# A change to a kernel

A Trainium2 kernel in Tile. Each change is traced through the code before it is run; then its result is given, and at the end why.

## The inputs

From the reference program:

~~~python
D_MODEL = 1024
BATCH = 1
SEQ = 256
DEPTH = 1
GRID_W = 64
N_MEM = 256
EPS = 1e-6
ATT_HEADS = 8
ATT_KV_HEADS = 2
ATT_HEAD_DIM = 64
ATT_WIDTH = ATT_HEADS * ATT_HEAD_DIM
KV_WIDTH = ATT_KV_HEADS * ATT_HEAD_DIM
ROPE_THETA = 10000.0
Q_BLOCK = 128
SGU_GROUPS = 4
SGU_WIDTH = 512
SGU_GROUP_CH = SGU_WIDTH // SGU_GROUPS
SGU_CHUNK = 128
IN_COLS = ATT_WIDTH + 2 * KV_WIDTH + 2 * SGU_WIDTH + 2 * D_MODEL
X_HEADS = 4
X_HEAD_DIM = 128
X_WIDTH = X_HEADS * X_HEAD_DIM
N_GROUPS = 4
EXPERTS_PER_GROUP = 4
N_EXPERTS = N_GROUPS * EXPERTS_PER_GROUP
TOP_K = 2
D_EXPERT = 512
DEPTH_2 = 2
N_MIXERS = 4
HEADS_PER_GROUP = 4
GROUP_WIDTH = D_MODEL // N_MIXERS
HD = GROUP_WIDTH // HEADS_PER_GROUP
MIX_WIDTH = N_MIXERS * GROUP_WIDTH
NSA_HEADS = HEADS_PER_GROUP
NSA_CMP_LEN = 32
NSA_CMP_STRIDE = 16
NSA_CMP_HIDDEN = 4 * HD
NSA_SEL_LEN = 64
NSA_TOPK = 16
NSA_WINDOW = 512
DIFF_HEADS = HEADS_PER_GROUP
DIFF_QK_DIM = HD // 2
DIFF_V_DIM = HD
GLA_HEADS = HEADS_PER_GROUP
HG_DK = HD
def setup_inputs(seed=0):
    out = dict(first_inputs(seed))
    for name, value in second_inputs(seed + 1).items():
        if name != "x":
            out[name + "_2"] = value
    return out
def setup_inputs(seed=0):
    import zlib
    import numpy as np
    out = dict(_drawn_inputs(seed))
    spreads = {}
    factors = {'nsa_qk_gain_2': 3.591,
     'diff_qk_gain_2': 3.562,
     'gla_norm_2': 2.947,
     'hgrn_norm_2': 3.634,
     'ple_norm_2': 19.249,
     'diff_lambda_2': 2.776,
     'diff_norm_2': 4.055}
    for name, (base, spread) in spreads.items():
        noise = np.random.default_rng([zlib.crc32(name.encode()), seed]).standard_normal(out[name].shape)
        drawn = base * np.exp(spread * noise) if base else spread * noise
        out[name] = __import__('jax').numpy.asarray(drawn.astype(out[name].dtype))
    for name, factor in factors.items():
        out[name] = (out[name] * factor).astype(out[name].dtype)
    return out
~~~

## The kernel

This version passes the check below. Parts that the changes do not touch are left out, as marked.

~~~python
import math
from contextlib import ExitStack, contextmanager
from functools import partial
from types import SimpleNamespace
import numpy as np
import concourse.bass as bass
import concourse.tile as tile
from concourse import mybir
from concourse._compat import with_exitstack
F32 = mybir.dt.float32
F32R = mybir.dt.float32r
BF16 = mybir.dt.bfloat16
I32 = mybir.dt.int32
U32 = mybir.dt.uint32
AF = mybir.ActivationFunctionType
ALU = mybir.AluOpType
AX = mybir.AxisListType
PSUM = bass.MemoryType.PSUM
S = 256
D = 1024
NEG = -1e30
EPS = 1e-6
def _cols(w, width):
    k, n = w.shape
    return w.reshape(k // 128, 128, n // width, width).transpose(2, 1, 0, 3)
def _rows(w, rows):
    k, n = w.shape
    return w.reshape(k // (128 * rows), rows, 128, n).transpose(0, 2, 1, 3)
def _gcol(g):
    return g.reshape(-1, 128).T
def _constants():
    f = np.float32
# ... lines 33 to 39 stand in the diff
    c["uincl"] = (r[:, None] <= r[None, :]).astype(f)
    c["causal"] = np.where(r[None, :] <= r[:, None], f(0), f(NEG))
    c["slots"] = np.broadcast_to(np.arange(128, dtype=f) - 1000, (128, 128))
    c["lower"] = np.broadcast_to(np.tri(8, k=-1, dtype=f).reshape(1, 64), (128, 64))
    for lv in (1, 2, 4, 8, 16):
        same = (r[:, None] // (2 * lv)) == (r[None, :] // (2 * lv))
        m = same & ((r[:, None] // lv) % 2 == 0) & ((r[None, :] // lv) % 2 == 1)
        c[f"lev{lv}"] = m.astype(f)[:, (r // lv) % 2 == 1]
    rows = S // 64
    row_ids = np.repeat(np.arange(rows), 64).astype(f)
    col_ids = np.tile(np.arange(64), rows).astype(f)
    inv = (f(10000.0) ** (-np.arange(16, dtype=f) / f(16))).astype(f)
    ang = np.concatenate([row_ids[:, None] * inv, col_ids[:, None] * inv], -1).astype(f)
    cc, ss = np.cos(ang), np.sin(ang)
    c["cos"] = np.repeat(cc, 2, 1).reshape(2, 128, 64).transpose(1, 0, 2).reshape(128, 128)
    sg = np.stack([-ss, ss], -1).reshape(S, 64)
    c["sin"] = sg.reshape(2, 128, 64).transpose(1, 0, 2).reshape(128, 128)
    n = np.arange(15)
    ok = (n[None, :] * 16 + 31) <= np.arange(S)[:, None]
    okp = np.zeros((2, 128, 16), f)
    okp[:, :, :15] = ok.reshape(2, 128, 15)
    c["cmpok"] = okp.transpose(1, 0, 2).reshape(128, 32)
    bb = np.full((2, 128, 16), NEG, f)
    bb[:, :, :15] = np.where(ok, f(0), f(NEG)).reshape(2, 128, 15)
    c["cmpbias"] = bb.transpose(1, 0, 2).reshape(128, 32)
    return c
_CONSTS = _constants()
_COFF = {}
_n = 0
for _k, _v in _CONSTS.items():
    _COFF[_k] = (_n, _v.shape[1])
    _n += _v.shape[1]
_CW = _n
_ROWS1 = [("g_q", 64), ("g_k", 64), ("ln_g", 512), ("ln_b", 512), ("b_s", 512), ("b_rg", 4), ("b_re", 16)]
_ROWS2 = [("b_gate", 128), ("lambda", 128)]
_IN2 = [256, 64, 64, 64, 64, 64, 64, 12, 256, 256, 256, 128, 128, 256, 16, 256, 256, 256, 256, 256]
def _offs(spec):
    o, n = {}, 0
    for k, w in spec:
        o[k] = (n, w)
        n += w
    return o, n
_R1, _R1W = _offs(_ROWS1)
_R2, _R2W = _offs(_ROWS2)
_ORDER1 = (
    "mn ck0 ck1 cv0 cv1 xn q0 q1 q2 tb ro v0 v1 ln u0 u1 tq h0 h1 g0 h2 h3 g1 h4 h5 g2 h6 h7 g3 s0 s1 "
    "g4 g5 g6 g7 m0 m1 m2 m3 m4 m5 m6 m7 a0 a1 a2 a3 b0 b1 b2 b3 cn cq0 ch0 ch1 cq1 ch2 ch3 ce0 ce1")
_ORDER2 = (
    "si di0 di1 gi nr sn ga dn s0 qk lq su l s1 s2 l64 c0 l32 dv l16 s3 d0 lv0 d1 d2 og0 c1 l8 l4 lv1 l2 og1 "
    "c2 l1 d3 l128 do c3 l0 m0 m1 lo m2 a0 e0 m3 a1 a2 b0 e1 b1 a3 e2 b2 e3 b3")
# ... lines 90 to 92 left out
_QPERM = np.concatenate([np.arange(h * 64, h * 64 + 64) for p in range(4) for h in (p, p + 4)])
def _layout(i):
    a = {}
    cat = np.concatenate
    a["x"] = i["x"].reshape(2, 128, D).transpose(1, 0, 2)
    a["mem"] = i["mem"].reshape(2, 128, D).transpose(1, 0, 2)
    a["consts"] = cat([np.asarray(v, np.float32) for v in _CONSTS.values()], 1)
# ... lines 100 to 107 left out
    q, k, v, su, sv, ga, gb = np.split(w, [512, 640, 768, 1280, 1792, 2816], axis=1)
# ... lines 109 to 117 left out
    gu = np.stack([i["w_gate"][0], i["w_up"][0]], 1).reshape(16, 2, 2, 4, 128, 512)
    a["w_gu1"] = gu.transpose(0, 1, 2, 4, 3, 5)
    a["w_d1"] = i["w_down"][0].reshape(16, 4, 128, 2, 512).transpose(0, 3, 2, 1, 4)
    for l in range(2):
        off = np.cumsum([0] + _IN2)
# ... lines 123 to 132 left out
        a[f"gc_{l}"] = np.stack([np.tile(g[0], 2), np.tile(g[2], 2), np.tile(g[3], 2), np.tile(g[1], 2),
                                 np.tile(dg[0], 4), np.tile(dg[1], 4)], 1)
        a[f"norms_{l}"] = cat([np.tile(i["diff_norm_2"][l], 4), np.tile(i["gla_norm_2"][l], 4),
                               np.tile(i["hgrn_norm_2"][l], 4)]).reshape(1, -1)
# ... lines 137 to 146 left out
    gu = np.stack([i["moe_w_gate_2"][0], i["moe_w_up_2"][0]], 1).reshape(8, 2, 2, 4, 128, 7, 512)
    a["w_gu2"] = gu.transpose(0, 5, 1, 2, 4, 3, 6)
    a["w_d2"] = i["moe_w_down_2"][0].reshape(8, 7, 2, 2, 128, D).transpose(0, 1, 2, 4, 3, 5)
    a["lb"] = i["hgrn_lb_logits_2"].reshape(1, 512)
    return {k: np.ascontiguousarray(v) for k, v in a.items()}
# ... lines 152 to 158 left out
class _Tiles:
    def __init__(self, early, first, rest):
        self.early, self.first, self.rest = early, first, rest
    def tile(self, shape, dt, name, tag=None, **k):
        return (self.first if (tag or name) in self.early else self.rest).tile(shape, dt, name=name, tag=tag or name, **k)
class _Prog:
    def __init__(self, ctx, tc, io, dump):
        self.tc, self.nc, self.io, self.dump_to = tc, tc.nc, io, dump
# ... lines 167 to 175 left out
        self.sp = None
# ... lines 177 to 180 left out
        self.psC = _Banks(*ones)
# ... lines 182 to 185 left out
        self.ident = self.c("ident")
# ... lines 187 to 189 left out
        self.side = []
# ... lines 191 to 196 left out
        self.mm_ins = None
# ... lines 198 to 201 left out
    def phase(self, name, hl, raw=0, early=(), whole=False, **counts):
        self.counts = counts
        with ExitStack() as ctx:
            pool = lambda n, bufs: ctx.enter_context(self.tc.tile_pool(name=name + n, bufs=bufs))
            first, dead = self.raws, early and pool("_e", 2)
            if raw:
                self.raws = [pool("_r", raw)] * raw + first
# ... lines 209 to 215 left out
            self.raws, self.hl = first, self.hls
        self.sp = None
    def c(self, name):
        o, w = _COFF[name]
        return self.consts[:, o:o + w]
# ... lines 221 to 224 left out
        return self.sp.tile([128, 2048], dt, name=name, tag="t8", bufs=self.counts["t8"])
# ... lines 226 to 228 left out
        return self.sp.tile(shape, dt, name=name, tag=tag, bufs=self.counts[tag])
    def bank(self, pool, name):
        return pool.take(name)
# ... lines 232 to 242 left out
    def load_halves(self, ap):
        ap = ap.rearrange("p k c -> p (k c)")
        pool = self.raws[self.turn_of % len(self.raws)]
        if pool is not self.hls[0] or self.turn_of == len(self.raws) and self.once:
            w = self.load(ap)
            return w[:, :1024], w[:, 1024:]
        self.turn_of += 1
        w = [pool.tile([128, 1024], F32R, name=n).bitcast(F32) for n in ("wh", "wl")]
        for i in range(2):
            self.nc.sync.dma_start(w[i], ap[:, i * 1024:(i + 1) * 1024])
        return w
    def load_ahead(self, *aps):
        for ap in aps:
            w = self.base.tile([128, 2048], F32, name="raw")
            self.nc.sync.dma_start(w[:, :ap.shape[1]], ap)
            self.ahead.append(w)
    def split(self, src):
# ... lines 260 to 265 left out
        hi = nc.scalar.copy(wh, src)
        lo = nc.vector.tensor_tensor(wl, src, wh.bitcast(F32), op=ALU.subtract)
# ... lines 268 to 279 left out
    def behind(self, ins, last):
        for i, to in zip(ins, last):
# ... lines 282 to 285 left out
    def mm3(self, out, lhs, rhs, first, last):
        nc = self.nc
        nc.tensor.matmul(out, lhs[0], rhs[1], start=first, stop=False)
        nc.tensor.matmul(out, lhs[1], rhs[0], start=False, stop=False)
        self.mm_ins = nc.tensor.matmul(out, lhs[0], rhs[0], start=False, stop=last)
    def warm(self, n):
        ps = self.bank(self.psC, "ps_w")
        for _ in range(n):
            ins = self.nc.tensor.matmul(ps, self.still, self.still[:, None, :].to_broadcast([128, 4, 128]), start=True, stop=True)
            self.behind((ins,), (self.mm_ins,))
# ... lines 296 to 316 left out
    def zero(self, t, to=0.0):
# ... lines 318 to 329 left out
    def scale_by(self, x, rs):
        nc = self.nc
        xs = self.t8("xs").rearrange("p (t d) -> p t d", t=2)
        for c in range(2):
            sl = slice(c * 512, (c + 1) * 512)
            for t in range(2):
                nc.vector.tensor_scalar(xs[:, t, sl], x[:, t, sl], rs[:, t:t + 1], None, op0=ALU.mult)
        return xs
# ... lines 338 to 355 left out
    def split_evac(self, hi, lo, src, scale=None):
        nc = self.nc
        if scale is None:
            return nc.scalar.copy(hi, src), nc.vector.tensor_tensor(lo, src, hi.bitcast(F32), op=ALU.subtract)
        return (nc.scalar.activation(hi, src, AF.Identity, scale=scale),
                nc.vector.scalar_tensor_tensor(lo, src, scale, hi.bitcast(F32), op0=ALU.mult, op1=ALU.subtract))
    def transposed(self, xs, gain, pool=None, tag="t8"):
# ... lines 363 to 365 left out
        for k2 in range(4):
            ps = self.bank(pool, "ps_tr").rearrange("p (k t) -> p k t", k=2)
            for k in range(2):
                for t in range(2):
                    nc.tensor.transpose(ps[:, k, t * 128:(t + 1) * 128],
                                        xs[:, t, (2 * k2 + k) * 128:(2 * k2 + k + 1) * 128], self.ident)
            for k in range(2):
                kk = 2 * k2 + k
                ins = self.split_evac(hi[:, kk], lo[:, kk], ps[:, k], gain[:, kk:kk + 1])
        self.gates, self.tr_ins = [()] * 2 + [ins] * 8, ins
        return hi, lo
    def part_out(self, w, ps, xt, k0, n, g, first, last):
        nc = self.nc
        for t in range(2):
            for k in range(n):
                self.mm3(ps[:, t], [a[:, k0 + k, t * 128:(t + 1) * 128] for a in xt],
                         [a[:, k * 256:(k + 1) * 256] for a in w], first and k + t == 0, last and t == 1 and k + 1 == n)
        if last:
            xs = self.x[:, :, g * 256:(g + 1) * 256]
            nc.vector.tensor_tensor(xs, xs, ps, op=ALU.add)
            self.squares(g, 4)
    def turned(self, src, name, pool):
        ps = self.bank(pool, name).rearrange("p (c t) -> p c t", c=2)
        for c in range(2):
            for t in range(2):
                self.nc.tensor.transpose(ps[:, c, t * 128:(t + 1) * 128], src(c, t), self.ident)
        return ps
    def attend(self, sc):
# ... lines 394 to 403 left out
        ps = self.turned(lambda c, t: pr[:, t, c * 128:(c + 1) * 128], "ps_p", self.psS)
        p_t = self.sp.tile([128, 2, 256], F32, name="p_t", bufs=4)
        nc.scalar.copy(p_t, ps)
        return p_t
    def mixer1(self):
        nc, io = self.nc, self.io
# ... lines 410 to 431 left out
        def cross_k(g):
            if g == 0:
                v.ck_t = self.t4("ck_t", [128, 4, 256])
            nc.scalar.copy(v.ck_t[:, 2 * g:2 * g + 2], cols_of(v.mt, io["w_ckv"][g], "ps_ck"))
        def cross_v(g):
            if g == 0:
                v.cv = self.t4("cv", [128, 2, 512])
            nc.scalar.copy(v.cv[:, :, g * 256:(g + 1) * 256], rows_of(v.mt, io["w_ckv"][2 + g], "ps_cv"))
# ... lines 440 to 455 left out
        def qkv(g):
# ... lines 457 to 459 left out
            if g < 2:
                nc.scalar.copy(v.qk[:, :, g * 256:(g + 1) * 256], ps)
            else:
                nc.scalar.copy(v.qk[:, :, 512:640], ps[:, :, :128])
                nc.scalar.copy(v.v, ps[:, :, 128:])
# ... lines 465 to 511 left out
        def turn_qk():
# ... lines 513 to 516 left out
            for t in range(2):
                nc.tensor.transpose(ps[:, t * 128:(t + 1) * 128], qk[:, t, 512:640], self.ident)
# ... lines 519 to 523 left out
        def head(h):
# ... lines 525 to 535 left out
            for k in range(2):
                for i, a in enumerate((v.p_t, p_t)):
                    sl = slice(64 * i, 64 * i + 64)
                    nc.tensor.matmul(o[sl], v.v[:, k, sl], a[:, k], start=k == 0, stop=k == 1)
            self.split_evac(v.ot[0][:, p], v.ot[1][:, p], o)
        def unit_mix(g2):
# ... lines 542 to 555 left out
            sl = slice(2 * g2, 2 * g2 + 2)
            nc.vector.tensor_tensor(tmp, tmp, v.u_t[:, sl], op=ALU.mult)
            self.split_evac(v.st[0][:, sl], v.st[1][:, sl], tmp)
# ... lines 559 to 578 left out
        def out(g, i):
            if i == 0:
# ... lines 581 to 583 left out
                v.out.append((w, self.bank(self.psA, "ps_r").rearrange("p (t c) -> p t c", t=2)))
# ... lines 585 to 594 left out
        def cross_head(h):
# ... lines 596 to 602 left out
            self.split_evac(v.ot[0][:, h], v.ot[1][:, h], o)
        def cross_out(i):
# ... lines 605 to 607 left out
            for g in range(2):
                w = self.split(v.wc[g][:, i * 1024:(i + 1) * 1024])
                for t in range(2):
# ... lines 611 to 613 left out
                    if i == 1:
                        xs = self.x[:, t, g * 512:(g + 1) * 512]
                        nc.vector.tensor_tensor(xs, xs, v.pc[g][t], op=ALU.add)
                        self.squares(g, 2, (t,))
        steps = dict(mn=mem_norm, xn=norm, ln=unit_norm, tb=tables, ro=rotate, tq=turn_qk, cn=cross_norm)
        def many(name, n, f):
            for i in range(n):
                steps[f"{name}{i}"] = partial(f, i)
# ... lines 622 to 629 left out
    def load_consts(self):
        nc, io = self.nc, self.io
        o, w = _COFF["ident"]
        nc.sync.dma_start(self.ident, io["consts"][:, o:o + w])
        nc.sync.dma_start(self.gcols, io["gcols"].rearrange("p (n k) -> p n k", k=8))
    def load_x(self):
        nc, io = self.nc, self.io
        nc.sync.dma_start(self.x, io["x"])
        o, w = _COFF["ident"]
# ... lines 639 to 657 left out
    def fill(self, n=1):
        for _ in range(n):
            if self.side:
                self.side.pop(0)()
    def before(self, v):
# ... lines 663 to 668 left out
        nc.vector.tensor_tensor(eq, other, own, op=ALU.is_equal)
# ... lines 670 to 692 left out
    def ranks(self, mask, n):
        nc = self.nc
        ps = self.bank(self.psC, "ps_rk")[:, :2 * n].rearrange("p (t n) -> p t n", t=2)
        before = self.c("before").bitcast(BF16)
# ... lines 697 to 699 left out
        rk = self.small("ranks", 2, n)
        nc.vector.scalar_tensor_tensor(rk, mask, -1000.0, ps, op0=ALU.mult, op1=ALU.add)
        return rk
    def split_rows(self, rs):
# ... lines 704 to 706 left out
        for t in range(2):
            for c in range(2):
                sl = slice(c * 512, (c + 1) * 512)
# ... lines 710 to 712 left out
        def low(t, c, last=None):
            sl = slice(c * 512, (c + 1) * 512)
            ins = nc.vector.scalar_tensor_tensor(l[:, t, sl], self.x[:, t, sl], rs[:, t:t + 1], h[:, t, sl].bitcast(F32),
                                                 op0=ALU.mult, op1=ALU.subtract)
            self.behind((ins,), (last,))
# ... lines 718 to 722 left out
    def overflow_flag(self, mask, n, rows):
        nc = self.nc
        ps = self.bank(self.psC, "ps_ct")[:, :n]
        for t in range(2):
            nc.tensor.matmul(ps, self.c("before").bitcast(BF16)[:, 128:], mask[:, t], start=t == 0, stop=t == 1)
        m = self.small("cnt", 1)
        nc.vector.tensor_reduce(m, ps, axis=AX.X, op=ALU.max)
# ... lines 730 to 732 left out
    def overflow(self, flag, parts, gain, comb, rk, n, rows, nf, gu, down):
        nc, tc = self.nc, self.tc
        over = self.small("over", 2, n)
        nc.vector.scalar_tensor_tensor(over, rk, rows - 1000.5, comb, op0=ALU.is_gt, op1=ALU.mult)
        some = nc.values_load(flag[0:1, 0:1])
        raws, self.raws, ahead, self.ahead = self.raws, [r for r in self.raws if r not in (self.base, self.hls[0])], self.ahead, []
        with tc.If(some > 0):
            idr = self.sp.tile([128, 128], F32R, name="idr", bufs=1)
            nc.vector.tensor_copy(idr, self.ident)
            xt = self.t8("xo").rearrange("p (k t) -> p k t", k=8)
            for k in range(8):
                ps = self.bank(self.psC, "ps_xo")[:, :256]
                for t in range(2):
                    for h in range(2):
                        nc.tensor.matmul(ps[:, t * 128:(t + 1) * 128], parts[h][:, t, k * 128:(k + 1) * 128], idr,
# ... lines 748 to 752 left out
            with tc.For_i(0, n, 1) as e:
# ... lines 754 to 756 left out
                for f in range(nf):
                    acc = []
                    for a, pool in ((0, self.psB), (1, self.psC)):
                        self.turn_of = 0
                        w = [self.load(gu(e, f, a, c)).rearrange("p (k c) -> p k c", k=4) for c in range(2)]
# ... lines 762 to 766 left out
                        acc.append(pss)
                    ht = self.t8("hto")[:, :1024].rearrange("p (k t) -> p k t", k=4)
                    for m in range(2):
                        sl = slice(2 * m, 2 * m + 2)
                        nc.scalar.activation(ht[:, sl], acc[0][m], AF.Silu)
                        nc.vector.tensor_tensor(ht[:, sl], ht[:, sl], acc[1][m], op=ALU.mult)
                    for c in range(2):
                        w = self.load(down(e, f, c))
                        for q, k, h, r in self.down_parts(w, nf, c):
                            for t in range(2):
                                nc.tensor.matmul(y[2 * t + h], ht[:, k, t * 128:(t + 1) * 128], r,
                                                 start=f == 0 and k == 0, stop=f == nf - 1 and k == 3)
                for t in range(2):
                    for c in range(2):
                        xo = self.x[:, t, c * 512:(c + 1) * 512]
                        nc.vector.scalar_tensor_tensor(xo, y[2 * t + c], oc[:, t:t + 1], xo, op0=ALU.mult, op1=ALU.add)
            for c in range(2):
                self.squares(c, 2)
        self.raws, self.ahead = raws, ahead
    def down_parts(self, w, nf, c):
        for q in range(4):
            part = w[:, q * 512:(q + 1) * 512]
            yield (q, q, c, part) if nf == 1 else (q, 2 * c + q // 2, q % 2, part)
    def moe1(self):
        nc, io = self.nc, self.io
        gain = self.gcols[:, 3]
        rs = self.rstd_x()
        self.once = [self.t8("x_t")]
        ps = self.logits(gain, self.w_r[0], 20, self.once[0])
        lg = self.small("lg", 2, 20)
        for t in range(2):
            nc.vector.scalar_tensor_tensor(lg[:, t], ps[:, t], rs[:, t:t + 1], self.b_r, op0=ALU.mult, op1=ALU.add)
        parts, low, rows = self.split_rows(rs)
        low(0, 0), low(0, 1)
        r = self.before(lg.rearrange("p t (s n) -> p (t s) n", n=4)).rearrange("p (t s) n -> p t s n", t=2)
        sh = [128, 2, 4, 4]
        sel = self.small("sel", 2, 4)
        selb = sel[:, :, :, None].to_broadcast(sh)
        mask = self.sp.tile([128, 2, 16], BF16, name="mask", bufs=1)
        groups = lambda a: a.rearrange("p t (g e) -> p t g e", g=4)
        nc.vector.tensor_scalar(sel, r[:, :, 0], 0.5, None, op0=ALU.is_lt)
        for t in range(2):
            ins = nc.vector.scalar_tensor_tensor(groups(mask)[:, t], r[:, t, 1:], 1.5, selb[:, t], op0=ALU.is_lt, op1=ALU.mult)
        low(1, 0, ins)
        rk = self.ranks(mask, 16)
        full, es, m4 = self.small("full", 2, 4, 4), self.small("es", 2, 4), self.small("m4", 2, 4)
        for a, o in ((groups(lg[:, :, 4:]), es), (groups(mask), m4)):
            nc.vector.tensor_tensor(full, a, selb, op=ALU.mult)
            nc.vector.tensor_reduce(o, full.rearrange("p t g e -> p t e g"), axis=AX.X, op=ALU.add)
        gv = self.shares("grp_s", self.exps("grp", lg[:, :, :4], 4), 4)
        w4 = self.top2(es, 4, m4)
        nc.vector.tensor_tensor(w4, w4, gv[:, :, None].to_broadcast([128, 2, 4]), op=ALU.mult)
        comb = self.small("comb", 2, 16)
# ... lines 820 to 913 stand in the diff
                nc.vector.tensor_tensor(xs, xs, y[2 * t + c], op=ALU.add)
                self.squares(c, 2, (t,))
        w = io["w_in2_0"].rearrange("g p k c -> g p (k c)")
        self.load_ahead(io["g_final"].broadcast_to([128, D]), w[3], w[4], w[5])
        self.overflow(flag, parts, gain, comb, rk, 16, 64, 1,
                      lambda e, f, a, c: io["w_gu1"][bass.ds(e, 1), a, c].rearrange("o p k c -> (o p) (k c)"),
                      lambda e, f, c: io["w_d1"][bass.ds(e, 1), c].rearrange("o p k c -> (o p) (k c)"))
        self.dump("x3", self.x)
    def norm2(self, l, gain):
        nc = self.nc
        if not self.first_norm:
            self.warm(16)
            return self.transposed(self.rms_x(), gain)
        self.first_norm, x = False, self.x
        self.warm(16)
        g = self.load(self.io["g_final"].broadcast_to([128, D]), D)
        ss = self.sum_x()
        rs, rq = (self.sp.tile([128, 2], F32, name="rs") for _ in range(2))
        self.rsqrt(rs, ss, 1.0 / D, EPS, 2)
        for c in range(2):
            for t in range(2):
                sl = slice(c * 512, (c + 1) * 512)
                nc.vector.tensor_tensor(x[:, t, sl], x[:, t, sl], g[:, sl], op=ALU.mult)
                nc.scalar.activation(self.junk[:, :512], x[:, t, sl], AF.Square, accum_out=self.ss[:, t, c:c + 1])
        su = self.sp.tile([128, 2], F32, name="ss")
        nc.vector.tensor_reduce(su, self.ss[:, :, :2], axis=AX.X, op=ALU.add)
        nc.vector.tensor_tensor(rq, rs, rs, op=ALU.mult)
        nc.vector.tensor_tensor(su, su, rq, op=ALU.mult)
        self.rsqrt(rq, su, 1.0 / D, EPS, 2)
        nc.vector.tensor_tensor(rq, rq, rs, op=ALU.mult)
        xs = self.scale_by(x, rq)
        xt = self.transposed(xs, gain)
        for c in range(2):
            for t in range(2):
                sl = slice(c * 512, (c + 1) * 512)
                nc.gpsimd.tensor_scalar(x[:, t, sl], x[:, t, sl], rs[:, t:t + 1], None, op0=ALU.mult)
        return xt
    def head_rstd(self, name, x, d, pool=True):
        nc = self.nc
        n = x.shape[2]
        r = self.sp.tile([128, 2, n // d], F32, name=name, bufs=1)
        for t in range(2):
            sq = self.sp.tile([128, 512], F32, name="hsq", tag="pr", bufs=3)
            nc.scalar.activation(sq[:, :n], x[:, t], AF.Square)
            nc.vector.tensor_reduce(r[:, t], sq[:, :n].rearrange("p (h d) -> p h d", d=d), axis=AX.X, op=ALU.add)
        f = r.rearrange("p t h -> p (t h)")
        self.rsqrt(f, f, 1.0 / d, EPS, 2 * n // d, pool)
        return r
    def mixer2(self, l):
        nc, io = self.nc, self.io
# ... lines 964 to 992 left out
        turned = partial(self.turned, pool=self.psS)
# ... lines 994 to 1001 left out
        def sparse_in():
            v.qn, v.vsw = self.tn("qn", "qn", [128, 2, 384]), one("vsw", 2, 128)
            nc.scalar.copy(v.qn[:, :, :256], rows_of(3, "ps_nq"))
            ps = rows_of(4, "ps_nk")
            nc.scalar.copy(v.qn[:, :, 256:], ps[:, :, :128])
            nc.scalar.copy(v.vsw, ps[:, :, 128:])
# ... lines 1008 to 1023 left out
        def sparse(h):
            pt = self.sparse_head(v.q_t, v.k_t, v.ng, h)
            if h % 2 == 0:
                v.pt = pt
                return
            vs = [[v.vsw[:, :, b * 64:(b + 1) * 64]] * 2 for b in range(2)]
            nc.scalar.copy(o_s[:, h // 2], self.pair_out((v.pt, pt), vs))
        def diff_in(g):
            if g == 0:
                v.dqk = self.tn("f4", "dqk", [128, 2, 512])
            nc.scalar.copy(v.dqk[:, :, g * 256:(g + 1) * 256], rows_of(5 + g, "ps_dqk"))
        def diff_norm():
# ... lines 1036 to 1040 left out
            for g, o in enumerate((v.dq_t, v.dk_t)):
                ps = turned(lambda c, t: dqk[:, t, g * 256 + c * 128:g * 256 + (c + 1) * 128], "ps_dt")
                nc.scalar.activation(o, ps, AF.Identity, scale=gc[:, 5:6] if g else gq[:, 1:2])
        def diff_v():
            v.dv = one("dv", 2, 256)
            nc.scalar.copy(v.dv, rows_of(7, "ps_dv"))
        def diff(h):
            if h == 0:
                v.diff = self.diff_head(l, v.dq_t, v.dk_t, row("lambda"))
            pt = v.diff(h)
            if h % 2 == 0:
                v.pd = pt
                return
            vs = [v.dv[:, :, n * 64:(n + 1) * 64] for n in (h - 1, h)]
            nc.scalar.copy(v.od[:, h // 2], self.pair_out((v.pd, pt), (vs, vs)))
        def narrow():
# ... lines 1057 to 1062 left out
            for j in range(2):
                nc.vector.tensor_copy(v.k2[:64, j], ps[64 * j:64 * j + 64, 0])
                nc.scalar.copy(v.k2[64:, j, :255], ps[64 * j:64 * j + 64, 0, 1:])
            v.sm = self.sp.tile([28, 256], F32, name="sm", bufs=1)
            nc.vector.tensor_copy(v.sm, ps[:28, 1])
        def gate_in():
            v.zz = self.tn("g3", "zz", [128, 2, 384])
            nc.scalar.copy(v.zz[:, :, :256], rows_of(0, "ps_rf"))
        def gates():
# ... lines 1072 to 1077 left out
            for t in range(2):
                nc.tensor.transpose(ps2[:, t * 32:t * 32 + 28], v.sm[:, t * 128:(t + 1) * 128], self.ident[:28, :28])
# ... lines 1080 to 1117 left out
        def linear_qk():
# ... lines 1119 to 1121 left out
            nc.scalar.copy(v.kt[:, 2], ps[:, 1])
        def linear_q():
            nc.scalar.copy(v.qt[:, :2], cols_of(2, "ps_rq"))
        def sums():
            b = one("gb", 3, 256)
            ps = self.bank(self.psL, "ps_kh").rearrange("p (c t) -> p c t", c=2)
            for c in range(2):
                for t in range(2):
                    nc.tensor.transpose(ps[:, c, t * 128:(t + 1) * 128], v.kh[:, t, c * 128:(c + 1) * 128], self.ident)
            nc.scalar.copy(v.kt[:, :2], ps)
            for c0, c1 in ((0, 2), (2, 3)):
# ... lines 1133 to 1137 left out
                nc.scalar.copy(b[:, c0:c1], ps[:, :c1 - c0])
            v.level = self.linear_attention(v.qt, v.kt, b)
        def linear_v(g):
            if g == 0:
                v.vv = self.tn("f4", "vv", [128, 2, 512])
            nc.scalar.copy(v.vv[:, :, g * 256:(g + 1) * 256], rows_of(8 + g, "ps_vv"))
# ... lines 1144 to 1172 left out
        def to_mix(c2):
# ... lines 1174 to 1181 left out
            sl = slice(2 * c2, 2 * c2 + 2)
            self.split_evac(v.mix[0][:, sl], v.mix[1][:, sl], ps)
        def out(g, m):
# ... lines 1185 to 1188 left out
            w, bank, parts, n = v.out[g]
            if m // 2 not in parts:
                parts[m // 2] = self.split(w[:, m // 2 * 1024:(m // 2 + 1) * 1024])
            self.part_out([a[:, m % 2 * 512:] for a in parts[m // 2]], bank, v.mix, 2 * m, 4 if m == 2 else 2, g, n == 0, n == 2)
# ... lines 1193 to 1195 left out
        for n in range(4):
            steps[f"s{n}"], steps[f"d{n}"] = partial(sparse, n), partial(diff, n)
            steps[f"c{n}"], steps[f"m{n}"] = partial(compress, n), partial(to_mix, n)
            steps[f"a{n}"], steps[f"e{n}"], steps[f"b{n}"] = (partial(out, n, m) for m in range(3))
        for n in range(2):
            steps[f"di{n}"], steps[f"lv{n}"], steps[f"og{n}"] = partial(diff_in, n), partial(linear_v, n), partial(out_gate, n)
# ... lines 1202 to 1208 left out
    def linear_attention(self, qt, kt, b):
# ... lines 1210 to 1212 left out
        for _ in range(2):
# ... lines 1214 to 1219 left out
            zs.append((zg, zh))
            xk.append(x)
        def fill_z(z, e, lv, first=False):
            sl = slice(0, lv) if first else slice(lv, 2 * lv)
# ... lines 1224 to 1227 left out
            for h in range(4):
                p = slice(32 * h, 32 * h + 32)
# ... lines 1230 to 1234 left out
            for h in range(2):
                p = slice(64 * h, 64 * h + 64)
# ... lines 1237 to 1241 left out
        def scores(x, z, i):
            js = slice(i * 128, i * 128 + 128)
# ... lines 1244 to 1248 left out
        turn = [0]
        def level(lv, vv=None, out=None):
            if lv is None:
                for par in range(2):
                    z = zs[par]
                    fill_z(z, None, 1, par == 0)
                    for i in range(2):
                        nc.vector.tensor_tensor(at[:, :, 2 * i, par::2], scores(kt, z, i),
                                                self.ident[:, None, par::2].to_broadcast([128, 8, 64]), op=ALU.mult)
                return
            if lv == 0:
                for c in range(2):
# ... lines 1261 to 1266 left out
                    nc.scalar.copy(out[:, 2 * c:2 * c + 2], ps)
                return
            z, x = zs[turn[0] % 2], xk[turn[0] % 2]
            turn[0] += 1
# ... lines 1271 to 1283 left out
            if lv == 128:
                ps = self.bank(self.psL, "ps_lg").rearrange("p (h t) -> p h t", h=4)
                nc.tensor.matmul(ps, x[:, 2, :128], z[0].rearrange("p h i t -> p h (i t)"), start=True, stop=True)
                nc.scalar.copy(at[:, :4, 1], ps)
# ... lines 1288 to 1291 left out
                nc.scalar.copy(at[:, 4:, 1], ps)
# ... lines 1293 to 1296 left out
            for i in range(2):
                ps = scores(x, z, i).rearrange("p h (n s) -> p h n s", s=lv)
                if lv >= 32:
                    for n in range(64 // lv):
                        r = slice(2 * n * lv, 2 * n * lv + lv)
                        nc.scalar.copy(at[r, :, 2 * i, (2 * n + 1) * lv:(2 * n + 2) * lv], ps[r, :, n])
# ... lines 1303 to 1306 left out
    def compressed(self, l, k2, pos, cw2, gc, q_t, ng, out):
        nc, io = self.nc, self.io
        ps = self.bank(self.psD, "ps_ch").rearrange("p (j c) -> p j c", j=2)
# ... lines 1310 to 1322 left out
        nc.scalar.copy(hid, ps)
# ... lines 1324 to 1326 left out
        ps = self.bank(self.psD, "ps_cht")[:, :128].rearrange("p (j c n) -> p j c n", j=2, c=2)
# ... lines 1328 to 1338 left out
        ps = self.bank(self.psD, "ps_cc")
# ... lines 1340 to 1345 left out
        for h in range(4):
            nc.scalar.copy(vc[32 * h:32 * h + 32, h], ps[32 * h:32 * h + 32, 64:128])
# ... lines 1348 to 1356 left out
        ps = self.bank(self.psD, "ps_kct")
        nc.tensor.transpose(ps[:, :15], kc.rearrange("p a d -> p (a d)"), self.ident[:15, :15])
        for a in range(2):
            r = slice(64 * a, 64 * a + 64)
# ... lines 1361 to 1364 left out
        ps = self.bank(self.psD, "ps_cs")[:, :128].rearrange("p (t h n) -> p t h n", t=2, h=4)
# ... lines 1366 to 1383 left out
        ps = self.bank(self.psD, "ps_pc")
        for t in range(2):
            nc.tensor.transpose(ps[:, t * 128:(t + 1) * 128], pc[:, t].rearrange("p h n -> p (h n)"), self.ident)
        pct = self.sp.tile([128, 256], F32, name="pct", bufs=1)
        nc.scalar.copy(pct, ps[:, :256])
        ps = self.bank(self.psD, "ps_co").rearrange("p (c t) -> p c t", c=2)
        for c in range(2):
            nc.tensor.matmul(ps[:, c], vc[:, 2 * c:2 * c + 2].rearrange("p h d -> p (h d)"), pct, start=True, stop=True)
        nc.vector.tensor_tensor(out, out, ps, op=ALU.add)
# ... lines 1393 to 1401 left out
    def sparse_head(self, q_t, k_t, ng, h):
        nc = self.nc
        c, hp = h // 2, slice(64 * (h % 2), 64 * (h % 2) + 64)
        causal = self.c("causal")[:, None, :].to_broadcast([128, 2, 128])
        pts = self.sp.tile([128, 2, 3, 128], F32, name="npt", tag="pt", bufs=3)
# ... lines 1407 to 1409 left out
        for t in range(2):
# ... lines 1411 to 1418 left out
            prs.append(pr)
# ... lines 1420 to 1425 left out
        for br in range(2):
            ps = self.bank(self.psS, "ps_np").rearrange("p (n t) -> p n t", n=4)
            for n, (t, k) in enumerate(((0, 0), (1, 0), (1, 1))):
                nc.tensor.transpose(ps[:, n], prs[t][:, br, k * 128:(k + 1) * 128], self.ident)
            nc.scalar.copy(pts[:, br], ps[:, :3])
        return pts
    def diff_head(self, l, q_t, k_t, lam):
# ... lines 1433 to 1443 left out
        def head(h):
# ... lines 1445 to 1447 left out
            for c in range(2):
                g = 2 * h + c
                u, r = g // 4, slice(32 * (g % 4), 32 * (g % 4) + 32)
# ... lines 1451 to 1457 left out
                for t in range(2):
                    sl = slice(t * 128, t * 128 + 128 * (t + 1))
# ... lines 1460 to 1462 left out
                prs.append(pr)
            nc.vector.reciprocal(sm, sm)
            nc.vector.tensor_scalar(sm[:, 2:], sm[:, 2:], nlam, None, op0=ALU.mult)
            pts = self.sp.tile([128, 2, 3, 128], F32, name="dpt", tag="pt", bufs=3)
            for c in range(2):
# ... lines 1468 to 1471 left out
                for n in range(3):
                    nc.tensor.transpose(ps[:, n], p[:, n * 128:(n + 1) * 128], self.ident)
                nc.scalar.copy(pts[:, c], ps[:, :3])
            return pts
        return head
    def ple_rows(self, l):
        nc, io = self.nc, self.io
# ... lines 1479 to 1482 left out
        for t in range(2):
            for c in range(2):
# ... lines 1485 to 1488 left out
                nc.scalar.copy(pp[:, t, c * 512:(c + 1) * 512], ps)
        return pp
    def ple(self, l, pp=None):
        nc, io = self.nc, self.io
        if l == 0:
            self.warm(16)
        xs = self.rms_x()
        pp = pp or self.ple_rows(l)
        xt = self.transposed(xs, self.gcols[:, 6 + 3 * l])
        for g in range(4):
# ... lines 1499 to 1502 left out
            sl = slice(g * 256, (g + 1) * 256)
# ... lines 1504 to 1512 left out
    def ffn(self):
        nc, io = self.nc, self.io
        xs = self.rms_x()
        pp = self.ple_rows(0)
        xt = self.transposed(xs, self.gcols[:, 5])
        y = [self.bank(self.psA, "ps_fy") for _ in range(4)]
        for j in range(14):
# ... lines 1520 to 1523 left out
            for m in range(2):
# ... lines 1525 to 1528 left out
                nc.scalar.activation(sg, ps[:, 0], AF.Silu)
                nc.vector.tensor_tensor(sg, sg, ps[:, 1], op=ALU.mult)
                nc.scalar.copy(hh[:, m], sg)
# ... lines 1532 to 1538 left out
        for t in range(2):
            for c in range(2):
                xs = self.x[:, t, c * 512:(c + 1) * 512]
                nc.vector.tensor_tensor(xs, xs, y[2 * t + c], op=ALU.add)
# ... lines 1543 to 1545 left out
    def moe2(self):
        nc, io = self.nc, self.io
# ... lines 1548 to 1550 left out
        ps = self.logits(gain, self.w_r[1], 8, self.once[1])
        lg = self.small("lg", 2, 8)
        nc.vector.tensor_tensor(lg, ps, rs[:, :, None].to_broadcast([128, 2, 8]), op=ALU.mult)
        parts, low, rows = self.split_rows(rs)
# ... lines 1555 to 1558 left out
        rk = self.ranks(mask, 8)
        comb = self.top2(lg, 8, mask)
        st = {}
        def places(g):
            oh = self.sp.tile([128, 2, 2, 128], F32R, name="oh", bufs=1)
            ins = nc.vector.tensor_tensor(oh, self.c("slots")[:, None, None, :].to_broadcast([128, 2, 2, 128]),
                                    rk[:, :, 2 * g:2 * g + 2, None].to_broadcast([128, 2, 2, 128]), op=ALU.is_equal)
            if g:
                self.behind((ins,), self.last_ev[1:])
            st["oh", g] = oh
            st["xe", g] = [self.t8("xe" + n, F32R).rearrange("p (k s) -> p k s", k=8) for n in "hl"]
            return ins
        def gather(g, k):
            oh, xe = st["oh", g], st["xe", g]
            ps = self.bank(self.psC if g else self.psG, "ps_ga")[:, :256]
            for n, (t, h) in enumerate((t, h) for t in range(2) for h in range(2)):
                nc.tensor.matmul(ps, parts[h][:, t, k * 128:(k + 1) * 128], oh[:, t].rearrange("p e s -> p (e s)"),
                                 start=n == 0, stop=n == 3)
            return self.split_evac(xe[0][:, k], xe[1][:, k], ps, gain[:, k:k + 1])
        def turn(e):
            ps = self.bank(self.psC, "ps_oh")
            for t in range(2):
                nc.tensor.transpose(ps[:, t * 128:(t + 1) * 128], st["oh", e // 2][:, t, e % 2].bitcast(F32), self.ident)
            oht = self.sp.tile([128, 256], F32R, name="oht", bufs=1)
            nc.scalar.copy(oht, ps[:, :256])
            st["oht", e] = oht
        def up(e, f):
            xe = st["xe", e // 2]
            es = slice(e % 2 * 128, e % 2 * 128 + 128)
            gu = []
            for a in range(2):
                ps = self.bank(self.psA, "ps_gu")
                for c in range(2):
                    w = self.weights(io["w_gu2"][e, f, a, c], 4)
                    for k in range(4):
                        self.mm3(ps, [p[:, 4 * c + k, es] for p in xe], w(k), c + k == 0,
                                 c == 1 and k == 3)
                    if 2 * a + c == 1:
                        turn_h(7 * e + f - 1)
                    self.fill()
                gu.append(ps)
            h = self.sp.tile([128, 512], F32, name="he", bufs=1)
            nc.scalar.activation(h, gu[0], AF.Silu)
            nc.vector.tensor_tensor(h, h, gu[1], op=ALU.mult)
            st["h", e, f] = h
        def turn_h(n):
# ... lines 1605 to 1607 left out
            ps = self.bank(self.psC, "ps_ht")
            for k in range(4):
                nc.tensor.transpose(ps[:, k * 128:(k + 1) * 128], h[:, k * 128:(k + 1) * 128], self.ident)
            ht = [self.sp.tile([128, 4, 128], F32R, name="ht" + n) for n in "hl"]
            self.split_evac(ht[0].rearrange("p k s -> p (k s)"), ht[1].rearrange("p k s -> p (k s)"), ps)
            st["ht", n] = ht
        def down(e, f):
            if f == 0:
                st["yd", e] = [self.bank(self.psB, "ps_yd") for _ in range(2)]
            yd, ht = st["yd", e], st["ht", 7 * e + f]
            for c in range(2):
                w = self.weights(io["w_d2"][e, f, c], 2)
                for k in range(2):
                    for n in range(2):
                        self.mm3(yd[n], [p[:, 2 * c + k] for p in ht], w(k, n * 512, (n + 1) * 512),
                                 f + c + k == 0, f == 6 and c + k == 2)
            if f == 6:
                st["o", e] = []
                for c in range(2):
                    o = [self.sp.tile([128, 512], F32R, name="oe" + n, tag="oe", bufs=3) for n in "hl"]
                    self.split_evac(o[0], o[1], yd[c])
                    st["o", e].append(o)
        def scatter(e, c, t):
            ps = self.bank(self.psC, "ps_sc")
            for n in range(2):
                self.mm_ins = nc.tensor.matmul(ps, st["oht", e][:, t * 128:(t + 1) * 128], st["o", e][c][n], start=n == 0, stop=n == 1)
            xo = self.x[:, t, c * 512:(c + 1) * 512]
            add = nc.vector.scalar_tensor_tensor(xo, ps, comb[:, t, e:e + 1], xo, op0=ALU.mult, op1=ALU.add)
            if e == 7:
                st["last"] = self.squares(c, 2, (t,)), add
        self.gate_splits(rows, low(1, 1, places(0)), [gather(0, k) for k in range(8)])
        flag = self.overflow_flag(mask, 8, 128)
        for n in range(57):
            e, f = divmod(n, 7)
            if n < 56:
                if f == 2:
                    self.side.append(partial(turn, e))
                if e % 2 == 1 and e < 7 and f == 3:
                    places(e // 2 + 1)
                    self.side += [partial(gather, e // 2 + 1, k) for k in range(8)]
                up(e, f)
            else:
                turn_h(55)
            if n > 0:
                down(*divmod(n - 1, 7))
                if f == 0:
                    self.side += [partial(scatter, e - 1, c, t) for c in range(2) for t in range(2)]
        self.fill(99)
        self.gates = [(), st["last"], st["last"]]
        flat = lambda a: a.rearrange("p k c -> p (k c)")
        self.load_ahead(flat(io["p_t_1"]), flat(io["w_pp_1"]), flat(io["w_ple_1"][0]), flat(io["w_ple_1"][1]))
        self.overflow(flag, parts, gain, comb, rk, 8, 128, 7,
# ... lines 1660 to 1663 left out
def tile_two_blocks(ctx, tc, io, out, dump=None, start=None):
# ... lines 1665 to 1692 left out
def kernel(**inputs):
# ... lines 1694 to 1697 left out
    arrays, io = {}, {}
    for name, a in _layout({k: np.asarray(v) for k, v in inputs.items()}).items():
        arrays[f"in_{name}"] = a
        io[name] = nc.dram_tensor(f"in_{name}", a.shape, mybir.dt.from_np(a.dtype), kind="ExternalInput").ap()
# ... lines 1702 to 1706 left out
~~~

## The check

Each version is built for the chip and then run in the instruction-level simulator with its race detector on. The run must end, and the outputs must be finite and agree with the reference within bounds. A version can fail by a data race, a semaphore race, a deadlock, NaN or inf, wrong values, a read of memory that it has not written, or a refusal by the build. The simulator fills memory that was never written with NaN and refuses most reads of bytes that still belong to an earlier tile. Tile gives a tile its slot at its first write; tiles of one tag take their slots in the order in which the code first writes them, while other ready work may be reordered; a deadlock over slots is found when the kernel is built.

## Change 1, to the kernel above

~~~diff
--- before.py
+++ after.py
@@ -33,7 +33,6 @@
     r = np.arange(128)
     c = {}
     c["ident"] = np.eye(128, dtype=f)
-    c["fold"] = np.eye(64, dtype=f)[r % 64]
     c["fold32"] = np.eye(32, dtype=f)[r % 32]
     ones = np.concatenate([r[:, None] < r[None, :], np.ones((128, 128), bool)], 1)
     c["before"] = np.where(ones, np.uint16(0x3F80), np.uint16(0)).view(f)
@@ -820,94 +819,99 @@
         nc.vector.tensor_tensor(groups(comb), w4[:, :, None, :].to_broadcast(sh), groups(mask), op=ALU.mult)
         self.dump("comb", comb)
         y = [self.bank(self.psA, "ps_y") for _ in range(4)]
-        fold = self.c("fold")
         st = {}
         def places(g):
-            oh = self.sp.tile([128, 2, 4, 2, 64], F32R, name="oh")
-            for t in range(2):
-                nc.vector.tensor_tensor(oh[:, t], self.c("slots")[:, None, None, :64].to_broadcast([128, 4, 2, 64]),
-                                        rk[:, t, 4 * g:4 * g + 4, None, None].to_broadcast([128, 4, 2, 64]), op=ALU.is_equal)
+            oh = self.sp.tile([128, 2, 4, 64], F32R, name="oh")
+            for t in range(2):
+                nc.vector.tensor_tensor(oh[:, t], self.c("slots")[:, None, :64].to_broadcast([128, 4, 64]),
+                                        rk[:, t, 4 * g:4 * g + 4, None].to_broadcast([128, 4, 64]), op=ALU.is_equal)
             st["oh", g] = oh
             st["xe", g] = self.t8("xe").rearrange("p (k e s) -> p k e s", k=8, e=4)
         def gather(g, k):
             oh, xe = st["oh", g], st["xe", g]
             ps = self.bank(self.psC if g else self.psG, "ps_ga")[:, :256].rearrange("p (e s) -> p e s", e=4)
             for n, (t, h) in enumerate((t, h) for t in range(2) for h in range(2)):
-                nc.tensor.matmul(ps, parts[h][:, t, k * 128:(k + 1) * 128], oh[:, t, :, 0], start=n == 0, stop=n == 3)
+                nc.tensor.matmul(ps, parts[h][:, t, k * 128:(k + 1) * 128], oh[:, t], start=n == 0, stop=n == 3)
             if k % 2:
                 nc.vector.tensor_scalar(xe[:, k], ps, gain[:, k:k + 1], None, op0=ALU.mult)
             else:
                 nc.scalar.activation(xe[:, k], ps, AF.Identity, scale=gain[:, k:k + 1])
-        def turn(e):
-            oh = st["oh", e // 4]
+        def turn(j):
+            oh = st["oh", j // 2][:, :, 2 * (j % 2):2 * (j % 2) + 2].rearrange("p t e s -> p t (e s)").bitcast(F32)
             ps = self.bank(self.psC, "ps_oh")
             for t in range(2):
-                nc.tensor.transpose(ps[:, t * 128:(t + 1) * 128], oh[:, t, e % 4].bitcast(F32), self.ident)
-            for t in range(2):
-                nc.tensor.matmul(ps[:, 256:257], oh[:, t, e % 4].bitcast(F32), comb[:, t, e:e + 1], start=t == 0, stop=t == 1)
-            oht = self.sp.tile([128, 256], F32R, name="oht", bufs=4)
-            cw = self.sp.tile([128, 1], F32, name="cw", bufs=4)
+                nc.tensor.transpose(ps[:, t * 128:(t + 1) * 128], oh[:, t], self.ident)
+            for t in range(2):
+                nc.tensor.matmul(ps[:, 256:258], oh[:, t], comb[:, t, 2 * j:2 * j + 2], start=t == 0, stop=t == 1)
+            oht = self.sp.tile([128, 256], F32R, name="oht", bufs=3)
+            cw = self.sp.tile([128, 1], F32, name="cw", bufs=3)
             nc.scalar.copy(oht, ps[:, :256])
-            nc.scalar.copy(cw, ps[:, 256:257])
-            st["oht", e] = oht, cw
-        def halves(ps, x, ap, first=True, last=True):
-            w = self.load_halves(ap)
+            for b in range(2):
+                r = slice(64 * b, 64 * b + 64)
+                nc.scalar.copy(cw[r], ps[r, 256 + b:257 + b])
+            st["oht", j] = oht, cw
+        def products(ps, xs, aps, first=True, last=True):
+            ws = [self.load_halves(ap) for ap in aps]
             for k in range(4):
-                nc.tensor.matmul(ps[64 * (k % 2):64 * (k % 2) + 64], x[:, k], w[k // 2][:, k % 2 * 512:(k % 2 + 1) * 512], start=first and k < 2, stop=last and k > 1)
-        def up(e, a):
-            xe = st["xe", e // 4]
+                for b in range(2):
+                    nc.tensor.matmul(ps[64 * b:64 * b + 64], xs(k, b), ws[b][k // 2][:, k % 2 * 512:(k % 2 + 1) * 512],
+                                     start=first and k == 0, stop=last and k == 3)
+        def up(j, a):
+            xe = st["xe", j // 2]
             ps = self.bank(self.psB, "ps_gu")
             for c in range(2):
-                halves(ps, xe[:, 4 * c:4 * c + 4, e % 4], io["w_gu1"][e, a, c], c == 0, c == 1)
-                self.fill()
-            sb = self.sp.tile([128, 512], F32, name="gu_sb", bufs=3)
-            nc.scalar.copy(sb, ps)
-            st["gu", e, a] = sb
-        def hidden(e):
-            pt = self.bank(self.psC, "ps_gt").rearrange("p (a f s) -> p a f s", a=2, f=4)
-            for a in range(2):
-                for f in range(4):
-                    nc.tensor.matmul(pt[:, a, f], st["gu", e, a][:, f * 128:(f + 1) * 128], fold, start=True, stop=True)
-            ht = self.sp.tile([128, 4, 64], F32, name="ht")
-            nc.scalar.activation(ht, pt[:, 0], AF.Silu)
-            nc.vector.tensor_tensor(ht, ht, pt[:, 1], op=ALU.mult)
-            st["ht", e] = ht
-        def down(e):
+                products(ps, lambda k, b: xe[:, 4 * c + k, 2 * (j % 2) + b], [io["w_gu1"][2 * j + b, a, c] for b in range(2)],
+                         c == 0, c == 1)
+                self.fill(2)
+            if a == 0:
+                st["h", j] = self.sp.tile([128, 512], F32, name="gu_sb")
+                nc.scalar.activation(st["h", j], ps, AF.Silu)
+            else:
+                nc.vector.tensor_tensor(st["h", j], st["h", j], ps, op=ALU.mult)
+        def hidden(j):
+            pt = self.bank(self.psC, "ps_gt")
+            for f in range(4):
+                nc.tensor.transpose(pt[:, f * 128:(f + 1) * 128], st["h", j][:, f * 128:(f + 1) * 128], self.ident)
+            ht = self.sp.tile([128, 4, 128], F32, name="ht")
+            nc.scalar.copy(ht.rearrange("p f s -> p (f s)"), pt)
+            st["ht", j] = ht
+        def down(j):
+            ht = st["ht", j]
             for c in range(2):
                 ps = self.bank(self.psC, "ps_d")
-                halves(ps, st["ht", e], io["w_d1"][e, c])
+                products(ps, lambda k, b: ht[:, k, 64 * b:64 * b + 64], [io["w_d1"][2 * j + b, c] for b in range(2)])
                 o = [self.sp.tile([128, 512], F32R, name="oe" + n) for n in "hl"]
-                self.split_evac(o[0], o[1], ps, st["oht", e][1])
-                st["o", e, c] = o
-        def scatter(e):
+                self.split_evac(o[0], o[1], ps, st["oht", j][1])
+                st["o", j, c] = o
+        def scatter(j):
             for c in range(2):
                 for t in range(2):
-                    for n, o in enumerate(st["o", e, c]):
-                        self.mm_ins = nc.tensor.matmul(y[2 * t + c], st["oht", e][0][:, t * 128:(t + 1) * 128], o,
-                                         start=e + n == 0, stop=e == 15 and n + 1 == len(st["o", e, c]))
+                    for n, o in enumerate(st["o", j, c]):
+                        self.mm_ins = nc.tensor.matmul(y[2 * t + c], st["oht", j][0][:, t * 128:(t + 1) * 128], o,
+                                                       start=j + n == 0, stop=j == 7 and n == 1)
         low(1, 1)
         places(0)
         for k in range(8):
             gather(0, k)
         flag = self.overflow_flag(mask, 16, 64)
-        def second(e):
-            up(e, 1)
-            self.side.append(partial(turn, e))
-            if e == 15:
+        def second(j):
+            up(j, 1)
+            self.side.append(partial(turn, j))
+            if j == 7:
                 self.fill(99)
-            if e < 12:
-                if e % 4 == 0:
-                    places(e // 4 + 1)
-                self.side += [partial(gather, e // 4 + 1, k) for k in range(8) if k // 3 == e % 4]
-        def first(e):
-            if e % 4 == 3:
+            if j < 6:
+                if j % 2 == 0:
+                    places(j // 2 + 1)
+                self.side += [partial(gather, j // 2 + 1, k) for k in range(8) if k // 5 == j % 2]
+        def first(j):
+            if j % 2 == 1:
                 self.fill(99)
-            up(e, 0)
+            up(j, 0)
         parts_of = {"u": first, "v": second, "h": hidden, "d": down, "s": scatter}
-        for e in range(18):
+        for j in range(10):
             for n, lag in _TURN:
-                if 0 <= e - lag < 16:
-                    parts_of[n](e - lag)
+                if 0 <= j - lag < 8:
+                    parts_of[n](j - lag)
         for t in range(2):
             for c in range(2):
                 xs = self.x[:, t, c * 512:(c + 1) * 512]
~~~

### Trace

1. The diff in order.
 - Constant `fold` leaves `c`; `_COFF` and `_CW` shift by 64 columns.
 - `places`: `oh` goes from [128,2,4,2,64] to [128,2,4,64] F32R; `xe` keeps tag t8 and its shape.
 - `gather`: moving operand becomes `oh[:, t]`.
 - `turn(j)`: now handles two experts, one psC bank, `oht` and `cw` with bufs 4 to 3.
 - `halves` becomes `products`: expert b goes to PSUM partitions 64b to 64b+63.
 - `up(j, a)`: psB bank, `fill(2)` per c, Silu and product into tag `gu_sb`, whose explicit bufs=3 is dropped.
 - `hidden`, `down`, `scatter`: `ht` is [128,4,128], and the loops count 8 pairs.
 - `second`, `first`, main loop: new schedule for `places`, `gather`, `turn` and `fill(99)`.

2. Does removing `fold` break a reader? The only printed reader, `fold = self.c("fold")`, is deleted. Offsets are recomputed from `_CONSTS`, and `a["consts"]` concatenates the same dictionary, so the remaining names agree. Left-out lines cannot be checked.

3. Is `oh` still right? `slots[:64]` holds -1000 to -937, and `rk` holds rank-1000 for a chosen token. Equality gives a one at slot = rank, in shape [128,4,64] on both operands. `gather` streams 4·64 = 256 columns into `ps` of shape [128,4,64]. Shapes agree, and 256 fp32 is half a bank.

4. Can `turn` merge e and s? For j=1, `oh[:, :, 2:4]` has e step 64 and s step 1 with 64 elements, so (e s) is one run of 128. Each transpose is [128,128] to columns 0 to 255. The matmul into 256:258 uses `comb[:, t, 2:4]`, with start at t=0. That start clears bits over the whole bank, not data (the Trainium skill's page on PSUM), and nothing accumulates in columns 0 to 255, so the transposed data survives. Row 64b+s, column 256+b is the weight of expert 2j+b at slot s, exactly what `nc.scalar.copy(cw[r], ps[r, 256 + b:257 + b])` picks.

5. Do the two expert groups in `products` clear each other's bits? b=0 writes partitions 0 to 63, quadrants 0 and 1; b=1 writes 64 to 127, quadrants 2 and 3. The same PSUM page has zero regions per bank × quadrant, so the `start` at k=0 of b=1 leaves b=0's partial sums alone. For `up`, start is at c=0, k=0 and stop at c=1, k=3. Each group has eight products over K=1024, complete.

6. Do `hidden`, `down` and `scatter` keep the algebra? `st["h", j]` is [(b s), 512]; four 128×128 transposes give [f, (b s)] filling 512 columns, one bank. `down` takes `ht[:, k, 64b:64b+64]` against the rows of expert b. `scatter` contracts 128 rows (b s), summing both experts. Start falls at j+n=0 and stop at j=7, n=1. VectorE reads a single PSUM input in the `up` product, which is allowed.

7. Slots: `gu_sb` holds one tile per pair rather than two per expert. The default buffer count of `self.sp` is in left-out lines, though `norm2` keeps `rs` and `rq` alive together under one name in a pool of this kind, which suggests at least two. `_TURN` is also left out; ten trips for eight pairs implies lags of at most 2. No failure is shown here.

8. Now the side queue. `fill(n)` pops up to n entries from the front. The printed appends are in `second`, and the printed pops are in `up` and in two `fill(99)` calls. Take u(j), v(j), u(j+1) as the order first.
 - Before the loop, `gather(0, k)` runs for all eight k, so pairs 0 and 1 (group j//2 = 0) read a complete `xe`.
 - second(0): `up(0,1)`, then append turn(0), `places(1)` creates `st["xe", 1]`, then gather(1,k) for `k // 5 == 0`, k = 0 to 4. Queue: 6.
 - first(1): j odd, `fill(99)` empties the queue: turn(0) and gathers 0 to 4 are issued. `up(1,0)` pops nothing.
 - second(1): `up(1,1)` pops nothing, then append turn(1) and gather(1,k) for `k // 5 == 1`, k = 5, 6, 7. Queue: 4.
 - first(2): j even, so `if j % 2 == 1` skips the drain. `up(2,0)` starts with group `j // 2` = 1.

9. Is `xe` of group 1 complete when pair 2 reads it? In `up(2,0)`:
 - c=0 reads `xe[:, 4 * c + k, ...]`, blocks 0 to 3: written by the first drain.
 - `self.fill(2)` pops turn(1) and gather(1,5).
 - c=1 reads blocks 4, 5, 6, 7. Blocks 4 and 5 are written; gather(1,6) and gather(1,7) are still queued.
 - The second `self.fill(2)` then issues gathers 6 and 7, after the matmuls that needed them.
 So `xe[:, 6]` and `xe[:, 7]` are read before the code writes them. Dependencies follow program order: a write coming later is ordered behind the read, not in front of it.

10. Can another order in the hidden `_TURN` rescue this? Gathers 5 to 7 are appended only at the end of second(1). If u(2) came before v(1), they would be queued later still. `hidden`, `down` and `scatter` contain no `fill` call. Anything extra already in the queue would delay gathers 6 and 7 further. The old schedule appended its last gathers at e%4==2 and drained at e%4==3, ahead of the next group; the new drain at j%2==1 comes before the last append. The same gap repeats for pairs 4 and 6.

11. What do those bytes hold? The `xe` tile of group 1 is a fresh t8 tile, given its slot by gather(1,0); blocks 6 and 7 cover columns 1536 to 2047. They hold either an earlier t8 tile's data, whose read is refused, or never-written NaN. Finite wrong sums would need the read to be let through.

12. Remaining places: turn(1) is issued within `up(2,0)`. After the last append in second(7), `fill(99)` issues turn(7) before any later `down(7)` or `scatter(7)`. Three `oht` buffers for pairs within a lag of 2 show no printed cycle.

13. Forecast: the algebra of the pairing and the PSUM groups hold, but pair 2 consumes two gathered blocks before their gathers, on every schedule. The first failure expected is a read of bytes not yet written or still belonging to the previous t8 tile; NaN downstream would be secondary.

Verdict before the run: it reads memory that it has not written, or goes out of bounds (chance of passing: 4 in 100).

### Result

The version read memory that it had not written, or went out of bounds.

~~~text
RuntimeError: Attempt to read data for sbuf tensor xe_2793 (id: 322) accessed memory that's potentially conflicting with
  - wl_2498 (line 264, id: 280)
~~~

## Trying a fix

Steps 8 and 9 found this fault. The unwritten bytes of `xe_2793` (id 322) still count as those of `wl_2498` (id 280), from line 264. A repair can drain the queue before each even pair; `first` is where a new group's reads begin.

~~~diff
--- before.py
+++ after.py
@@ -905,5 +905,5 @@
                 self.side += [partial(gather, j // 2 + 1, k) for k in range(8) if k // 5 == j % 2]
         def first(j):
-            if j % 2 == 1:
+            if j % 2 == 0:
                 self.fill(99)
             up(j, 0)
~~~

Before pair 2 the drain now issues turn(1) and gathers 5 to 7, so all eight blocks are written first; pairs 4 and 6 follow alike. For odd pairs, the four `fill(2)` calls pop eight, more than the six entries queued by `second(j - 1)`. The build already passed with almost the same order, and no tile grows. Left to chance are the hidden `_TURN`, which likely runs `v` before the next `u`, and a fault behind the first one. Chance of passing: 86 in 100.

The patched version passed the check.

The run confirms the order of drain and first reads in the simulator; the patched version was not run on a chip. The patch cures the fault. It gives up the spreading of four entries, a `turn` and three gathers, over `up(j, 0)` of pairs 2, 4 and 6, and drops the drain before odd pairs. That `v` runs before the next `u` was a guess at the left-out `_TURN`. The pass bears it out: were `u` of pair 2 ahead of `v` of pair 1, gathers 5 to 7 would not yet be queued at the drain, and `up(2, 0)` would still read blocks 5 to 7 unwritten.

## Why change 1 failed

The rule is the check's own: most reads of bytes that still belong to an earlier tile are refused, and this one was. A read waits only for writes that the code issues before it, so work on `self.side` protects a reader only once it has been popped.

Before the change, the last gathers of a group were queued at `e % 4 == 2` and drained at `e % 4 == 3`, one expert ahead of the next group. By the code, a chip would multiply stale bytes into experts 4 and 5 as well (not run).

The trace in hindsight. Step 9 decided it, with the queue counts of step 8 (6, then 4) recounting correctly.

Step 11's "an earlier t8 tile's data" was a guess: the message names `wl`, whose tag is in left-out lines of `split`. The result settles step 11's doubt in favour of a refused read over NaN. That the tile is group 1's is likely, since the message does not give the group.

Steps 7, 8 and 12 rested on the left-out `_TURN` or the left-out pool defaults. The passing build and run of the patched version also settle the doubts on `gu_sb`, `oht` and the PSUM groups, the first two at the build, the last in the simulator only.

To carry over. When work queued on a side list is regrouped and its drain is moved, replay the queue by hand up to the first consumer of each group, and check that every entry that writes what the consumer reads has been popped before it. A full drain after the last append does this, and so do enough counted pops.
